# A change to a kernel

A Trainium2 kernel in raw Bass. Each change is traced through the code before it is run; then its result is given, and at the end why.

## The inputs

From the reference program:

~~~python
D_MODEL = 1024
BATCH = 1
SEQ = 256
DEPTH = 2
MIX_WIDTH = D_MODEL
POOL_WIDTH = MIX_WIDTH // 2
POOL_WINDOWS = (2, 4, 8, 16)
POOL_GROUPS = len(POOL_WINDOWS)
POOL_GC = POOL_WIDTH // POOL_GROUPS
N_HEADS = 4
QK_NOPE = 128
QK_ROPE = 64
V_HEAD = 128
QK_HEAD = QK_NOPE + QK_ROPE
MLA_WIDTH = N_HEADS * V_HEAD
Q_LORA = 384
KV_LORA = 256
ROPE_THETA = 10000.0
SOFTMAX_SCALE = 1.0 / math.sqrt(QK_HEAD)
Q_BLOCK = 128
IN_COLS = POOL_WIDTH + Q_LORA + KV_LORA + QK_ROPE
D_FF = 2816
N_SUBLAYERS = 3
EPS = 1e-6
DEPTH_2 = 1
D_MIX = D_MODEL
D_SSM = D_MIX // 2
D_ATTN = D_MIX - D_SSM
SSM_GROUP = 16
N_SSM_GROUPS = D_SSM // SSM_GROUP
SSM_STATE = 64
DT_MIN = 1e-3
DT_MAX = 1e-1
HEAD_DIM = 64
N_HEADS_2 = D_ATTN // HEAD_DIM
MOBA_BLOCK = 256
MOBA_TOPK = 3
Q_CHUNK = 16
D_FF_2 = -(-8 * D_MODEL // (3 * 256)) * 256
RMS_EPS = 1e-6
_first_inputs = second_inputs
_narrow_inputs = second_inputs
_drawn_inputs = setup_inputs
def setup_inputs(seed=0):
    out = dict(first_inputs(seed))
    for name, value in second_inputs(seed + 1).items():
        if name != "x":
            out[name + "_2"] = value
    return out
def setup_inputs(seed=0):
    import zlib
    import numpy as np
    out = dict(_drawn_inputs(seed))
    spreads = {}
    factors = {'q_a_norm': 3.371, 'ssm_a_re_2': 2.887}
    for name, (base, spread) in spreads.items():
        noise = np.random.default_rng([zlib.crc32(name.encode()), seed]).standard_normal(out[name].shape)
        drawn = base * np.exp(spread * noise) if base else spread * noise
        out[name] = __import__('jax').numpy.asarray(drawn.astype(out[name].dtype))
    for name, factor in factors.items():
        out[name] = (out[name] * factor).astype(out[name].dtype)
    return out
~~~

## The kernel

This version passes the check below. Parts that the changes do not touch are left out, as marked.

~~~python
import math
from contextlib import ExitStack
import numpy as np
import concourse.bass as bass
from concourse import mybir
F32 = mybir.dt.float32
F32R = mybir.dt.float32r
I32 = mybir.dt.int32
ALU = mybir.AluOpType
ACT = mybir.ActivationFunctionType
AX = mybir.AxisListType
P = 128
D = 1024
S = 256
TT = S // P
KC = D // P
FF = 2816
FB = FF // P
DEPTH = 2
# ... lines 20 to 23 left out
QCH, KVCH = 3, 2
# ... lines 25 to 29 left out
SPLITS = UNITS - 1
PADT = 16
# ... lines 32 to 37 stand in the diff
MASKED = -1e30
TWO_PI = 2 * math.pi
ROUND = 12582912.0
C_FREQ, C_SIGN, C_ARE, C_AIM, C_DT, C_ID = 0, 1, 2, 18, 34, 50
# ... lines 42 to 47 left out
L_ADA, L_NORM, L_PSC, L_QN, L_KVN, L_N = 0, 72, 96, 100, 103, 105
B_MIX, B_FFN, B_SSM, B_ATT, B_GLU, B_SKIP, B_FIN = 0, 8, 16, 20, 24, 28, 32
# ... lines 50 to 66 left out
        self.engine, self.sem, self.n = engine, sem, 0
    def did(self, instruction):
        instruction.then_inc(self.sem, 1)
        self.n += 1
    def settle(self):
        self.engine.wait_ge(self.sem, self.n)
    def then(self, instruction):
        self.did(instruction)
        self.settle()
def program(nc, x_in, positions, consts, cols, rows, ada, ffn_gu, ffn_dn, mix_w, mix2_w, out):
    ctx = ExitStack()
    with ctx:
        def sem(name):
            return ctx.enter_context(nc.semaphore(name))
        def bank(name):
            return ctx.enter_context(nc.psum_tensor(name, [P, 512], F32))
        def sb(stack, name, shape, dt=F32):
            return stack.enter_context(nc.sbuf_tensor(name, shape, dt))
        x = sb(ctx, "x", [P, KC, S])
        xn = sb(ctx, "xn", [P, TT, D])
        sq_x = xn[:, :, :].rearrange("p t d -> p (t d)").rearrange("p (c s) -> p c s", c=KC)
        x_tok = x[:, :, :].rearrange("p c s -> p (c s)").rearrange("p (t d) -> p t d", t=TT)
        hT = sb(ctx, "hT", [P, KC, S])
        hT_hi = sb(ctx, "hT_hi", [P, KC, S], F32R)
        hT_lo = sb(ctx, "hT_lo", [P, KC, S], F32R)
        raw_gu = sb(ctx, "raw_gu", [P, 2, 2 * KC * P])
        raw_dn = sb(ctx, "raw_dn", [P, 2, D])
        zero = sb(ctx, "zero", [P, 16], F32R)
# ... lines 95 to 98 left out
        gate_b = sb(ctx, "gate_b", [P, D])
        cst = sb(ctx, "cst", [P, C_N])
        lc = sb(ctx, "lc", [P, L_N])
        cosT = sb(ctx, "cosT", [P, S])
        sinT = sb(ctx, "sinT", [P, S])
        ones = sb(ctx, "ones", [P, P])
# ... lines 105 to 113 left out
        mag = sb(ctx, "mag", [P, ST])
        cos1 = sb(ctx, "cos1", [P, ST])
        sin1 = sb(ctx, "sin1", [P, ST])
        cre = sb(ctx, "cre", [P, ST])
        cim = sb(ctx, "cim", [P, ST])
        cz = sb(ctx, "cz", [P, 2, ST, 2, 16])
        sp = sb(ctx, "sp", [P, 8, ST])
        wpow = sp
        ident = cst[:, C_ID:C_ID + P]
        fold = cst[:, C_FOLD:C_FOLD + P]
# ... lines 124 to 137 stand in the diff
        area.close()
        rmsT = sb(ctx, "rmsT", [P, S])
        rstdT = sb(ctx, "rstdT", [P, S])
        work = ExitStack()
        pro = sb(work, "pro", [P, STAGES, D])
        work.close()
        work = ExitStack()
# ... lines 145 to 152 left out
        work = ExitStack()
# ... lines 154 to 187 left out
        prec = sb(work, "prec", [P, HEADS, 2])
        work.close()
# ... lines 190 to 209 stand in the diff
        psum2, prec2 = (sp[:, r, :].rearrange("p (t h) -> p t h", t=2) for r in (5, 6))
        work.close()
        pos_i = hT[:, 3, :].bitcast(I32)
        gu_bank = [bank("gu_bank0"), bank("gu_bank1")]
        yb = [bank(f"y_bank{n}") for n in range(4)]
        tb = [bank("t_bank0"), bank("t_bank1")]
        zb = [*gu_bank, *tb]
# ... lines 217 to 224 left out
        wg_loaded, rows_loaded, stored = sem("wg_loaded"), [sem("row_loaded0"), sem("row_loaded1")], sem("stored")
        dve_step, act_step, pool_step = sem("dve_step"), sem("act_step"), sem("pool_step")
        ones_set, c_ready, bbd_done = sem("ones_set"), sem("c_ready"), sem("bbd_done")
# ... lines 228 to 234 left out
        gu_hi_done, gu_lo_done, dn_hi_done, dn_lo_done = sem("gu_hi_done"), sem("gu_lo_done"), sem("dn_hi_done"), sem("dn_lo_done")
        gu1_hi_half = sem("gu1_hi_half")
        gu_ps, silu_done, prod_done, act_hi_done, act_done, dn_used, y_ps = (
            sem("gu_ps"), sem("silu_done"), sem("prod_done"), sem("act_hi_done"), sem("act_done"), sem("dn_used"), sem("y_ps"))
        tile_ps, tile_out, wout_done, mix_done = sem("tile_ps"), sem("tile_out"), sem("wout_done"), sem("mix_done")
        w_hi_done, w_lo_done = sem("w_hi_done"), sem("w_lo_done")
# ... lines 241 to 249 stand in the diff
            sem("sc2_ps"), sem("sm2_done"), sem("negm2_done"), sem("p2_done"), sem("pt_ps"), sem("pt_out"), sem("o_ps"), sem("o_done"),
            sem("o_rooted"), sem("on_done"), sem("ot_ps"), sem("kz_zero"))
        post_sq, post_rooted = sem("post_sq"), sem("post_rooted")
# ... lines 253 to 255 left out
        def tok(t):
            return slice(P * t, P * (t + 1))
# ... lines 258 to 291 left out
        def y_part(dc, mixer):
            if mixer or dc < 4:
                return yb[dc // 2][:, S * (dc % 2):S * (dc % 2 + 1)]
            return (*yb[2:], *tb)[dc - 4][:, 0:S]
        def ss_bank(kt):
# ... lines 297 to 302 stand in the diff
        NORMS = 3 * DEPTH
        HT_TOK = KC * (NORMS + 1)
        Y_TOK = KC * NORMS
        @block.sync
        def _(sp_):
            def load_gu(g, b):
                sp_.dma_start(raw_gu[:, b, :], ffn_gu[g]).then_inc(gu_loaded[b], 16)
            def load_dn(g, b):
                sp_.dma_start(raw_dn[:, b, :], ffn_dn[g]).then_inc(dn_loaded[b], 16)
# ... lines 312 to 319 left out
            def first_blocks(base):
                for n in (FB - 2, FB - 1):
                    next_block(base, n, n % 2)
            def units(src, at, which, used):
                for n in which:
                    if n >= RING:
                        sp_.wait_ge(*used(n - RING))
                    sp_.dma_start(ring[:, n % RING, :], src[at + n])\
                       .then_inc(unit_loaded[n % RING], 16)
# ... lines 329 to 354 left out
            for l in range(DEPTH):
# ... lines 356 to 358 left out
                units(mix_w, UNITS * l, range(RING, UNITS), mixer_used(l))
                ffn_loads(2 * FB * l + FB)
                sp_.wait_ge(gg_done, 3 * l + 3)
# ... lines 362 to 373 stand in the diff
            ffn_loads(4 * FB)
            for t in range(TT):
                for b in range(2):
                    sp_.wait_ge(x_tok_ready, 2 * TT + 2 * t + b + 1)
                    sp_.dma_start(out.rearrange("(t p) d -> p t d", p=P)[:, t, half(b)], x_tok[:, t, half(b)]).then_inc(stored, 16)
            sp_.wait_ge(stored, 16 * 2 * TT)
        @block.gpsimd
        def _(pool):
# ... lines 382 to 385 left out
            def fetch(q):
                pool.wait_ge(mod_step, q - STAGES + 1)
                pool.dma_start(stage[:, q % STAGES, :], ada[q]).then_inc(ada_loaded[q % STAGES], 16)
            for q in range(PRO, 96):
# ... lines 390 to 396 stand in the diff
            t1 = ma[:, 0, :].rearrange("p (s h) -> p s h", h=16)
            t2 = ma[:, 1, :].rearrange("p (s h) -> p s h", h=16)
            wide = [P, ST, 16]
            for r, (fr, fi, op) in enumerate(((bre, bim, ALU.subtract), (bim, bre, ALU.add))):
                step.did(pool.tensor_tensor(t1, fr, cre[:, :].unsqueeze(2).to_broadcast(wide), ALU.mult))
# ... lines 402 to 409 stand in the diff
                    step.then(pool.tensor_scalar(cz[rows_, n, :, g, :], src[rows_], sign, None, ALU.mult))
            pool.sem_inc(bbd_done, 1)
# ... lines 412 to 431 stand in the diff
                to = ss_bank(kt)
                if kt and kt % 3 != 2:
# ... lines 434 to 461 left out
            def split_unit(mixer, m):
                pe.wait_ge(w_lo_done, SPLITS * mixer + m + 1)
                return unit_home(m)
            def product(to, w):
                for c in range(KC):
                    last = passes(to, [a[:, tok(c)] for a in w], (hT_hi[:, c, :], hT_lo[:, c, :]), c == 0, c == KC - 1)
                return last
# ... lines 469 to 687 left out
            for l in range(DEPTH):
# ... lines 689 to 696 left out
                if l < DEPTH - 1:
                    pe.wait_ge(prod_done, FB * (2 * l + 2))
                    pe.wait_ge(rms_ready, 3 * l + 4)
                    for bank_ in gu_bank:
# ... lines 701 to 720 stand in the diff
                        last = passes(zb[t][:, :], (hT_hi[:, c, tok(t)], hT_lo[:, c, tok(t)]), [a[:, half(c % 2)] for a in w], c == 0, c == KC - 1)
                        if c == KC - 1:
# ... lines 723 to 752 stand in the diff
                pe.matmul(to[:, S:S + P], ident, tri, start=False, stop=True).then_inc(sc2_ps, 1)
# ... lines 754 to 806 stand in the diff
            def mix_chunk(i):
                w = split_unit(DEPTH, 16 + i)
                pe.wait_ge(mix2_done, max(2, i // 2 + 1))
                return w
            def w_out(i):
                w = mix_chunk(i)
                for t in range(TT):
# ... lines 814 to 839 stand in the diff
            w = mix_chunk(KC - 2)
# ... lines 841 to 851 left out
        def _(act):
            step = Steps(act, act_step)
            eps = tiny[:, 0:1]
# ... lines 855 to 900 left out
            def split_unit(mixer, m, n, used):
                act.wait_ge(*unit_loaded_at(mixer, n))
                if used:
                    act.wait_ge(*used)
                act.activation(unit_home(m)[0], ring[:, n % RING, :], ACT.Copy).then_inc(w_hi_done, 1)
            def split(l, m):
                split_unit(l, m, m + (m >= POOL_UNIT), split_used(l, m - SLOTS) if m >= 5 else None)
            def split2(m):
                split_unit(DEPTH, m, m, split_used2(m - SLOTS) if m >= 5 else None)
# ... lines 910 to 955 left out
                def softmax(h):
                    act.wait_ge(negm_ready, HEADS * l + h + 1)
                    for t, part_ in enumerate((slice(0, P), slice(P, P + S))):
                        act.activation(pm[:, h, part_], pm[:, h, part_], ACT.Exp, bias=negm[:, h, t:t + 1], scale=MLA_SCALE,
                                       accum_out=psum_[:, h, t:t + 1]).then_inc(p_ready, 1)
# ... lines 961 to 1027 left out
            for l in range(DEPTH):
# ... lines 1029 to 1046 left out
                else:
# ... lines 1048 to 1052 left out
                    act.wait_ge(lc_loaded, 16 * DEPTH + 16)
                table(ACT.Sqrt)
                squares(3 * l + 3)
# ... lines 1056 to 1129 stand in the diff
            table(ACT.Sqrt)
# ... lines 1131 to 1137 stand in the diff
                for t in range(TT):
                    a, b = ss[:, 2 * t:2 * t + 1], ss[:, 2 * t + 1:2 * t + 2]
                    act.wait_ge(y_ps, Y_TOK + 4 * n + 2 * t + 1)
                    act.activation(xn[:, t, half(0)], banks[2 * t][:, :], ACT.Square, accum_out=a).then_inc(post_sq, 1)
# ... lines 1142 to 1157 left out
        def _(dve):
# ... lines 1159 to 1242 left out
                def lo(n):
                    dve.wait_ge(hT_hi_done, HT_TOK + n + 1)
                    chunks = ht_step(n)
                    dve.tensor_tensor(hT_lo[:, chunks, :], hT[:, chunks, :], hT_hi[:, chunks, :].bitcast(F32), ALU.subtract).then_inc(hT_lo_done, 1)
# ... lines 1247 to 1274 left out
                def product(n):
                    b = n % 2
                    dve.wait_ge(silu_done, base + n + 1)
                    dve.tensor_tensor(prod[:, b, :], sg[:, b, :], gu_bank[b][:, S:2 * S], ALU.mult).then_inc(prod_done, 1)
# ... lines 1279 to 1325 left out
                def lo(m):
                    split(l, m, m + (m >= POOL_UNIT))
# ... lines 1328 to 1462 left out
            def rotation_tables(a, g):
                n, each = 2 ** a, min(ST, 512 // 2 ** a)
                ss_ = slice(each * g, each * (g + 1))
                wide = [P, each, n]
                e_c, e_s = ecos[:, ss_, 0:n], esin[:, ss_, 0:n]
                w_c, w_s = (wpow[:, r, ss_].unsqueeze(2).to_broadcast(wide) for r in (0, 1))
                o1, o2 = (to[:, :, :].rearrange("p a b -> p (a b)")[:, 0:each * n].rearrange("p (s n) -> p s n", n=n) for to in (ma, mb))
# ... lines 1470 to 1475 left out
            def square_rotation():
                step.did(dve.tensor_tensor(wpow[:, 2, :], wpow[:, 0, :], wpow[:, 0, :], ALU.mult))
                step.did(dve.tensor_tensor(wpow[:, 3, :], wpow[:, 1, :], wpow[:, 1, :], ALU.mult))
# ... lines 1479 to 1506 stand in the diff
                    if l == 0 and n == 0:
# ... lines 1508 to 1515 left out
            def second_beside(l):
                first = first_col("g", 3 * l + 2)
# ... lines 1518 to 1594 left out
            def lo(m):
                split(DEPTH, m, m)
            lo(3)
            for c in range(KC):
                dve.scalar_tensor_tensor(x[:, c, :], x[:, c, :], lc[:, B_FIN + c:B_FIN + c + 1], rstdT[:, :], ALU.mult, ALU.mult).then_inc(xf_ready, 1)
            lo(4)
# ... lines 1601 to 1638 stand in the diff
            for t in range(TT):
                dve.tensor_tensor(xn[:, t, 0:512].rearrange("p (h n) -> p h n", n=HD2), zb[t][:, :].rearrange("p (h n) -> p h n", n=HD2),
                                  prec2[:, t, :].unsqueeze(2).to_broadcast([P, HEADS2, HD2]), ALU.mult).then_inc(o_done, 1)
            for t in range(TT):
                dve.wait_ge(o_rooted, t + 1)
# ... lines 1644 to 1650 stand in the diff
                dve.tensor_tensor(hT_lo[:, pair, :], hT[:, pair, :], hT_hi[:, pair, :].bitcast(F32), ALU.subtract).then_inc(mix2_done, 1)
# ... lines 1652 to 1701 left out
        first = [a[f"ffn{n}_w_{kind}"][l] for l in range(DEPTH) for n in (1, 2)]
# ... lines 1703 to 1778 left out
~~~

## The check

Each version is built for the chip and then run in the instruction-level simulator with its race detector on. The run must end, and the outputs must be finite and agree with the reference within bounds. A version can fail by a data race, a semaphore race, a deadlock, NaN or inf, wrong values, a read of memory that it has not written, or a refusal by the build. The simulator fills memory that was never written with NaN and refuses most reads of bytes that still belong to an earlier tile. The race detector takes semaphore waits and drains, with what follows from them, as order. Queue order serves between TensorE's matmuls and transposes, except in the row-tile case below; on another engine it does not order a compute instruction's write after an earlier compute instruction's read, whatever the distance. It also counts as data races, when nothing orders them, two engines on one PSUM bank and 32-partition quadrant, reads included; two matmuls from different row tiles of one tiling mode into one bank and quadrant; and two Pool instructions in which different Q7 cores both read or both write the same 16 partitions, the cores being counted from each operand's start partition. A wait on an engine's compute instruction covers its earlier compute instructions. Most reads of SBUF or PSUM bytes last written under another tensor's name are refused, padding included.

## Change 1, to the kernel above

~~~diff
--- before.py
+++ after.py
@@ -32,6 +32,8 @@
 HEADS2, HD2 = 8, 64
 ST = 16
 UT = 4
+LIFT = 4
+MT = S // LIFT
 UNITS2 = 24
 RING = 3
 SLOTS = 3
@@ -124,14 +126,19 @@
         mask = cst[:, C_MASK:C_MASK + 384]
         area = ExitStack()
         stage = sb(area, "stage", [P, STAGES, D])
+        bbd = sb(area, "bbd", [P, 2, ST, 2, 16])
         area.close()
-        ecos = sb(ctx, "ecos", [P, ST, S])
-        esin = sb(ctx, "esin", [P, ST, S])
-        bbd = sb(ctx, "bbd", [P, 2, UT, 4, 2, 16])
+        bbk = sb(ctx, "bbk", [P, 2, LIFT, ST, 32])
+        czk = sb(ctx, "czk", [P, 2, LIFT + 1, ST, 32])
         area = ExitStack()
         c_row = sb(area, "c_row", [P, D])
         area.close()
         row_b = sb(ctx, "row_b", [P, D])
+        ecos = row_b[:, :].rearrange("p (s m) -> p s m", s=ST)
+        esin = cz[:, :, :, :, :].rearrange("p r s g h -> p (r s g h)").rearrange("p (s m) -> p s m", s=ST)
+        decay = gate_b[:, :].rearrange("p (s m) -> p s m", s=ST)
+        wg = bbk[:, :, :, :, :].rearrange("p r k s c -> p (r k s c)")[:, 0:UT * 512].rearrange("p (c n) -> p c n", c=UT)
+        win = raw_gu[:, :, :].rearrange("p r (u k n) -> p r u k n", u=UT, k=LIFT)
         ma = sb(ctx, "ma", [P, 2, S])
         area = ExitStack()
         mb = sb(area, "mb", [P, 2, S])
@@ -190,20 +197,16 @@
         work = ExitStack()
         u2 = sb(work, "u2", [P, UT, S])
         q2 = sb(work, "q2", [P, UT, S])
-        keys_ = ExitStack()
-        kz = sb(keys_, "kz", [P, HEADS2, S])
-        keys_.close()
-        wg = sb(work, "wg", [P, UT, 512])
+        kz = sb(work, "kz", [P, HEADS2, S])
         v2 = sb(work, "v2", [P, TT, 512])
-        bbT = sb(work, "bbT", [P, 2, UT, P])
+        near = sb(work, "near", [P, UT, LIFT, P])
         vin = sb(work, "vin", [P, 2, S])
-        ysc = sb(work, "ysc", [P, 3, 2, S])
+        ysc = sb(work, "ysc", [P, 2, S])
         mc = sb(work, "mc", [P, 2, 2, S])
-        ms = sb(work, "ms", [P, 2, 2, S])
         y2 = sb(work, "y2", [P, UT, S])
         sq2 = q2
-        pm2 = gate_b[:, 0:768].rearrange("p (h n) -> p h n", h=2)
-        pT2 = row_b[:, 0:768].rearrange("p (h n) -> p h n", h=2)
+        pm2 = xn[:, :, :].rearrange("p t d -> p (t d)")[:, 0:1536].rearrange("p (h n) -> p h n", h=4)
+        pT2 = hT[:, 0:6, :].rearrange("p c s -> p (c s)").rearrange("p (h n) -> p h n", h=4)
         sig = hT[:, 0:UT, :]
         rmax2 = sb(work, "rmax2", [P, HEADS2, 2])
         negm2 = sb(work, "negm2", [P, HEADS2, 2])
@@ -241,9 +244,9 @@
         sq_ready, lat_ss, lat_rooted, lat_done = sem("sq_ready"), sem("lat_ss"), sem("lat_rooted"), sem("lat_done")
         kr_turned, kr_ps, kr_ready, qr_ready, diff_ready = sem("kr_turned"), sem("kr_ps"), sem("kr_ready"), sem("qr_ready"), sem("diff_ready")
         sc_ps, sm_done, negm_ready, p_ready, pn_ready = sem("sc_ps"), sem("sm_done"), sem("negm_ready"), sem("p_ready"), sem("pn_ready")
-        tables_done, bb_ps, bb_done, bu_ps, bu_used, scanned, turned, states_done, c_ps, skip_done, v_used = (
-            sem("tables_done"), sem("bb_ps"), sem("bb_done"), sem("bu_ps"), sem("bu_used"), sem("scanned"), sem("turned"), sem("states_done"),
-            sem("c_ps"), sem("skip_done"), sem("v_used"))
+        lift_ready, win_ps, win_out, near_zero, near_ps, near_out, near_done, u_out = (
+            sem("lift_ready"), sem("win_ps"), sem("win_out"), sem("near_zero"), sem("near_ps"), sem("near_out"), sem("near_done"), sem("u_out"))
+        bu_ps, bu_used, states_done, c_ps, v_used = sem("bu_ps"), sem("bu_used"), sem("states_done"), sem("c_ps"), sem("v_used")
         gelu_done, glu_ps, sig_done, glu_done, sq2_done, ssm_ss, ssm_rooted, mix2_done = (
             sem("gelu_done"), sem("glu_ps"), sem("sig_done"), sem("glu_done"), sem("sq2_done"), sem("ssm_ss"), sem("ssm_rooted"), sem("mix2_done"))
         sc2_ps, sm2_done, negm2_done, p2_done, pt_ps, pt_out, o_ps, o_done, o_rooted, on_done, ot_ps, kz_zero = (
@@ -297,6 +300,8 @@
             return (tb[1] if kt % 3 == 2 else gu_bank[0])[:, 0:S]
         def bank_full(dc, mixer):
             return dc - dc % 2 + 2 if mixer or dc < 4 else dc + 1
+        def head_bank(h):
+            return (*tb, *yb[:2])[h % 4]
         HT_STEPS = (0, 1, 2, 4, 6)
         def ht_step(n):
             return slice(HT_STEPS[n], (*HT_STEPS, KC)[n + 1])
@@ -362,12 +367,20 @@
                 sp_.dma_start(lc[:, :], cols[l + 1]).then_inc(lc_loaded, 16)
                 if l == DEPTH - 1:
                     units(mix2_w, 0, range(RING), mixer2_used)
-                first_blocks(2 * FB * l + FB)
-            units(mix2_w, 0, range(RING, 19), mixer2_used)
-            sp_.wait_ge(sc2_ps, HEADS2)
+                    for n in (FB - 2, FB - 1):
+                        sp_.wait_ge(dn_lo_done, 3 * FB + n + 1)
+                        load_dn(3 * FB + n + 2, n % 2)
+                else:
+                    first_blocks(2 * FB * l + FB)
+            units(mix2_w, 0, range(RING, 8), mixer2_used)
+            sp_.wait_ge(near_ps, 1)
             for n in range(2):
                 sp_.dma_start(wg[:, 2 * n:2 * n + 2, :], mix2_w[UNITS2 + n].rearrange("p (c n) -> p c n", c=2)).then_inc(wg_loaded, 16)
-            units(mix2_w, 0, range(19, UNITS2), mixer2_used)
+            units(mix2_w, 0, range(8, 16), mixer2_used)
+            sp_.wait_ge(bu_ps, 1)
+            for n in range(2):
+                load_gu(4 * FB + n, n)
+            units(mix2_w, 0, range(16, UNITS2), mixer2_used)
             sp_.wait_ge(o_ps, HEADS2)
             for n, to in enumerate((row_b, gate_b)):
                 sp_.dma_start(to[:, :], rows[n + 1:n + 2].to_broadcast([P, D])).then_inc(rows_loaded[n], 16)
@@ -390,7 +403,7 @@
                 fetch(q)
             pool.wait_ge(prep_dve, 1)
             pool.wait_ge(masks_loaded, 16)
-            step.did(pool.memset(bbd[:, :, :, :, :, :], 0.0))
+            step.did(pool.memset(bbd[:, :, :, :, :], 0.0))
             step.then(pool.memset(cz[:, :, :, :, :], 0.0))
             bre, bim = (cst[:, c:c + 256].rearrange("p (s h) -> p s h", h=16) for c in (C_BRE, C_BIM))
             c_re, c_im = (cst[:, c:c + 256].rearrange("p (s h) -> p s h", h=16) for c in (C_CRE, C_CIM))
@@ -402,8 +415,7 @@
                 step.then(pool.tensor_tensor(t2, fi, cim[:, :].unsqueeze(2).to_broadcast(wide), ALU.mult))
                 for g in range(2):
                     rows_ = slice(64 * g, 64 * g + 64)
-                    to = bbd[rows_, r, :, :, g, :].rearrange("p u j h -> p (u j) h")
-                    step.then(pool.tensor_tensor(to, t1[rows_], t2[rows_], op))
+                    step.then(pool.tensor_tensor(bbd[rows_, r, :, g, :], t1[rows_], t2[rows_], op))
             for n, (src, sign) in enumerate(((c_re, 1.0), (c_im, -1.0))):
                 for g in range(2):
                     rows_ = slice(64 * g, 64 * g + 64)
@@ -412,20 +424,11 @@
             for q in range(96, COLS):
                 fetch(q)
             pool.wait_ge(tile_ps, TILES * DEPTH + 3)
+            pool.memset(near[:, :, :, :], 0.0).then_inc(near_zero, 1)
+            pool.wait_ge(near_zero, 1)
             for h in range(HEADS2):
                 pool.memset(kz[64 * (1 - h % 2):64 * (2 - h % 2), h, :], 0.0).then_inc(kz_zero, 1)
                 pool.wait_ge(kz_zero, h + 1)
-            pool.wait_ge(tables_done, 1)
-            for s in range(ST):
-                pool.wait_ge(scanned, s + 1)
-                if s >= 2:
-                    pool.wait_ge(c_ps, s - 1)
-                for to, table in ((mc, ecos), (ms, esin)):
-                    pool.tensor_tensor(to[:, s % 2, :, :], ysc[:, s % 3, :, :],
-                                       table[:, s, :].unsqueeze(1).to_broadcast([P, 2, S]), ALU.mult).then_inc(turned, 1)
-                pool.wait_ge(turned, 2 * s + 2)
-                pool.tensor_tensor(mc[:, s % 2, 0, :], mc[:, s % 2, 0, :], ms[:, s % 2, 1, :], ALU.subtract).then_inc(states_done, 1)
-                pool.tensor_tensor(mc[:, s % 2, 1, :], mc[:, s % 2, 1, :], ms[:, s % 2, 0, :], ALU.add).then_inc(states_done, 1)
         @block.tensor
         def _(pe):
             def sums(kt):
@@ -701,20 +704,34 @@
                         clear(bank_)
             sums_weighted()
             base = TILES * DEPTH
-            pe.wait_ge(bbd_done, 1)
+            def input_weights(which):
+                for n, u in enumerate(which):
+                    for r in range(2):
+                        for k in range(LIFT):
+                            last = pe.transpose(yb[2 * n + r][:, tok(k)], bbk[:, r, k, 4 * u:4 * u + 4, :].rearrange("p s c -> p (s c)"), ident)
+                        last.then_inc(win_ps, 1)
+            pe.wait_ge(lift_ready, 1)
             pe.wait_ge(x_ready, KC * NORMS)
-            for r in range(2):
-                for u in range(UT):
-                    last = pe.transpose(yb[2 + r][:, tok(u)], bbd[:, r, u, :, :, :].rearrange("p j g h -> p (j g h)"), ident)
-                last.then_inc(bb_ps, 1)
+            input_weights((0, 1))
             def col_tile(n):
                 if n >= 4:
-                    pe.wait_ge(tile_out, base + n - 3)
+                    pe.wait_ge(tile_out, base + (n - 3 if n < 6 else n - 1))
                 else:
                     pe.wait_ge(frms_ready, 1)
-                product(zb[n % 4][:, 0:S], split_unit(DEPTH, n)).then_inc(tile_ps, 1)
+                to = zb[n if n < 4 else n % 2]
+                product(to[:, 0:S], split_unit(DEPTH, n)).then_inc(tile_ps, 1)
+            def group(s):
+                return slice(32 * s, 32 * s + 32)
+            def near_weights():
+                pe.wait_ge(tile_out, base + 3)
+                for u in range(UT):
+                    for r in range(2):
+                        for s in range(4):
+                            last = pe.matmul(tb[0][group(s), P * u:P * (u + 1)], bbk[:, r, 0, 4 * u + s, :], czk[:, r, 0:LIFT, 4 * u + s, :],
+                                             start=r == 0, stop=r == 1)
+                last.then_inc(near_ps, 1)
             def value_unit(m):
-                pe.wait_ge(tile_out, base + 10)
+                pe.wait_ge(tile_out, base + 12)
                 w = split_unit(DEPTH, 12 + m)
                 for c in (2 * m, 2 * m + 1):
                     for t in range(TT):
@@ -723,30 +740,43 @@
                             last.then_inc(tile_ps, 1)
                 if m < 3:
                     last.then_inc(v_used, 1)
-            def inputs(s):
-                u, rows_ = s // 4, slice(32 * (s % 4), 32 * (s % 4) + 32)
-                if s >= 2:
-                    pe.wait_ge(bu_used, 2 * (s - 1))
+            def inputs():
+                pe.wait_ge(win_out, 2 * UT)
+                pe.wait_ge(u_out, UT)
+                for u in range(UT):
+                    for r in range(2):
+                        for j in range(LIFT):
+                            for s in range(4):
+                                last = pe.matmul(yb[s][:, P * u + MT * r:P * u + MT * (r + 1)], win[group(s), r, u, LIFT - 1 - j, :],
+                                                 u2[group(s), u, MT * j:MT * (j + 1)], start=j == 0, stop=j == LIFT - 1)
+                last.then_inc(bu_ps, 1)
+            def outputs(u):
+                to = tb[u % 2]
+                if u == 0:
+                    pe.wait_ge(near_done, UT)
+                    pe.wait_ge(tile_out, base + 4)
+                elif u >= 2:
+                    pe.wait_ge(gelu_done, u - 1)
+                pe.matmul(to[:, 0:S], zero[:, 0:1].to_broadcast([P, P]), zero[:, 0:1].to_broadcast([P, S]), start=True, stop=False)
+                for lag in range(1, LIFT):
+                    pe.matmul(to[:, MT * lag:S], near[:, u, lag, :], u2[:, u, 0:S - MT * lag], start=False, stop=False)
+                pe.wait_ge(states_done, 2 * u + 2)
                 for r in range(2):
-                    last = pe.matmul(yb[s % 2][:, S * r:S * (r + 1)], bbT[rows_, r, u, :], u2[rows_, u, :], start=True, stop=True)
-                last.then_inc(bu_ps, 1)
-            def outputs(s):
-                u, rows_ = s // 4, slice(32 * (s % 4), 32 * (s % 4) + 32)
-                to = yb[2 + u % 2][rows_, 0:S]
-                if s % 4 == 0 and u >= 2:
-                    pe.wait_ge(skip_done, u - 1)
-                for r in range(2):
-                    pe.wait_ge(states_done, 2 * s + r + 1)
-                    last = pe.matmul(to, cz[:, r, s, :, :].rearrange("p g h -> p (g h)"), mc[:, s % 2, r, :], start=r == 0, stop=r == 1)
+                    for j in range(LIFT):
+                        for s in range(4):
+                            pe.matmul(to[group(s), MT * j + 1:MT * (j + 1)], czk[:, r, j + 1, 4 * u + s, :], mc[:, u % 2, r, MT * s:MT * (s + 1) - 1], start=False, stop=False)
+                last = pe.matmul(to[:, 0:S], near[:, u, 0, :], u2[:, u, :], start=False, stop=True)
                 last.then_inc(c_ps, 1)
             tri = mask[:, 0:P]
             def scores(h):
                 if h == 0:
                     pe.wait_ge(tile_out, base + 12)
                     pe.wait_ge(kz_zero, HEADS2)
-                elif h >= 2:
-                    pe.wait_ge(pt_out, h - 1)
-                to = zb[2 + h % 2]
+                    pe.wait_ge(gelu_done, UT)
+                    pe.wait_ge(bu_used, 8 * UT)
+                elif h >= 4:
+                    pe.wait_ge(pt_out, h - 3)
+                to = head_bank(h)
                 pe.matmul(to[:, 0:P], q2[:, h // 2, tok(0)], kz[:, h, 0:P], start=True, stop=False)
                 pe.matmul(to[:, 0:P], ident, tri, start=False, stop=True)
                 pe.matmul(to[:, P:P + S], q2[:, h // 2, tok(1)], kz[:, h, :], start=True, stop=False)
@@ -754,53 +784,67 @@
             def turn2(h):
                 pe.wait_ge(p2_done, 2 * h + 2)
                 for c in range(3):
-                    last = pe.transpose(zb[2 + h % 2][:, tok(c)], pm2[:, h % 2, tok(c)], ident)
+                    last = pe.transpose(head_bank(h)[:, tok(c)], pm2[:, h % 4, tok(c)], ident)
                 last.then_inc(pt_ps, 1)
             def head_out2(h):
                 pe.wait_ge(pt_out, h + 1)
                 pe.wait_ge(tile_out, base + 14)
                 cols_ = slice(HD2 * h, HD2 * (h + 1))
-                pe.matmul(zb[0][:, cols_], pT2[:, h % 2, 0:P], v2[:, 0, cols_], start=True, stop=True)
-                pe.matmul(zb[1][:, cols_], pT2[:, h % 2, P:S], v2[:, 0, cols_], start=True, stop=False)
-                pe.matmul(zb[1][:, cols_], pT2[:, h % 2, S:S + P], v2[:, 1, cols_], start=False, stop=True).then_inc(o_ps, 1)
+                pe.matmul(zb[0][:, cols_], pT2[:, h % 4, 0:P], v2[:, 0, cols_], start=True, stop=True)
+                pe.matmul(zb[1][:, cols_], pT2[:, h % 4, P:S], v2[:, 0, cols_], start=True, stop=False)
+                pe.matmul(zb[1][:, cols_], pT2[:, h % 4, S:S + P], v2[:, 1, cols_], start=False, stop=True).then_inc(o_ps, 1)
             tiles = [(zb[n][:, 0:S], split_unit(DEPTH, n)) for n in range(3)]
             by_chunk(NORMS, [(to, lambda c, w=w: [a[:, tok(c)] for a in w], True, True, tile_ps) for to, w in tiles])
+            pe.wait_ge(win_out, 4)
+            input_weights((2, 3))
             col_tile(3)
-            pe.wait_ge(bb_done, 2)
+            pe.wait_ge(win_out, 2 * UT)
             for c in range(KC):
                 pe.wait_ge(xf_ready, c + 1)
                 for t in range(TT):
                     last = pe.transpose(yb[2 * t + c // 4][:, tok(c % 4)], x[:, c, tok(t)], ident)
             last.then_inc(xf_ps, 1)
             col_tile(4)
-            pe.wait_ge(tile_out, base + 4)
+            near_weights()
             pe.wait_ge(x_tok_copied, 4)
-            inputs(0)
-            inputs(1)
-            for s in range(ST):
-                if s < 7:
-                    col_tile(5 + s)
-                elif s < 11:
-                    value_unit(s - 7)
-                if s >= 1:
-                    outputs(s - 1)
-                if s + 2 < ST:
-                    inputs(s + 2)
-                for stage, first in ((head_out2, 11), (turn2, 10), (scores, 8)):
-                    if s >= first and (s - first) % 2 == 0:
-                        stage(s - first)
-                        stage(s - first + 1)
-            outputs(ST - 1)
-            for stage in (turn2, head_out2):
-                stage(HEADS2 - 2)
-                stage(HEADS2 - 1)
-            pe.wait_ge(wg_loaded, 32)
-            pe.wait_ge(bu_used, 2 * ST)
-            def glu(e, c):
-                pe.wait_ge(gelu_done, c + 1)
-                last = pe.matmul(yb[e][:, 0:S], wg[:, c, tok(e)], y2[:, c, :], start=c == 0, stop=c == UT - 1)
-                if c == UT - 1:
-                    last.then_inc(glu_ps, 1)
+            inputs()
+            for n in range(5, 9):
+                col_tile(n)
+            outputs(0)
+            col_tile(9)
+            outputs(1)
+            col_tile(10)
+            col_tile(11)
+            outputs(2)
+            for m in range(4):
+                value_unit(m)
+                if m == 1:
+                    outputs(3)
+            def glu(e):
+                if e == 0:
+                    pe.wait_ge(wg_loaded, 32)
+                for c in range(UT):
+                    last = pe.matmul(yb[2 + e // 2][:, S * (e % 2):S * (e % 2 + 1)], wg[:, c, tok(e)], y2[:, c, :], start=c == 0, stop=c == UT - 1)
+                last.then_inc(glu_ps, 1)
+            def pair(stage, p):
+                stage(2 * p)
+                stage(2 * p + 1)
+            pair(scores, 0)
+            pair(scores, 1)
+            glu(0)
+            pair(turn2, 0)
+            glu(1)
+            pair(scores, 2)
+            pair(head_out2, 0)
+            pair(turn2, 1)
+            glu(2)
+            pair(scores, 3)
+            pair(head_out2, 1)
+            pair(turn2, 2)
+            glu(3)
+            pair(head_out2, 2)
+            pair(turn2, 3)
+            pair(head_out2, 3)
             def w_out_part(i, w, t, b):
                 c = (UT + i) % KC
                 return passes(zb[2 * t + b][:, :], (hT_hi[:, c, tok(t)], hT_lo[:, c, tok(t)]), [a[:, half(b)] for a in w], i == 0, i == KC - 1)
@@ -814,26 +858,17 @@
                     for b in range(2):
                         last = w_out_part(i, w, t, b)
                 last.then_inc(wout_done, 1)
-            for c in range(2):
-                for e in range(2):
-                    glu(e, c)
             for t in range(TT):
                 pe.wait_ge(on_done, t + 1)
                 for c in range(4):
                     last = pe.transpose(tb[c // 2][:, S * (c % 2) + P * t:S * (c % 2) + P * (t + 1)], xn[:, t, 512 + P * c:512 + P * (c + 1)], ident)
                     if t == TT - 1 and c % 2:
                         last.then_inc(ot_ps, 1)
-            for c in (2, 3):
-                for e in range(2):
-                    glu(e, c)
-            for e in (2, 3):
-                for c in range(UT):
-                    glu(e, c)
             w_out(0)
             w_out(1)
             pe.wait_ge(sq2_done, UT)
             for c in range(UT):
-                last = pe.matmul(yb[2][:, 0:S], ones[:, :], sq2[:, c, :], start=c == 0, stop=c == UT - 1)
+                last = pe.matmul(yb[0][:, 0:S], ones[:, :], sq2[:, c, :], start=c == 0, stop=c == UT - 1)
             last.then_inc(ssm_ss, 1)
             for i in range(2, KC - 2):
                 w_out(i)
@@ -1056,74 +1091,104 @@
                 root(3 * l + 3)
                 if l < DEPTH - 1:
                     shifted(3 * l + 3)
+            def input_weights(n):
+                act.wait_ge(win_ps, n + 1)
+                act.activation(win[:, n % 2, n // 2, :, :].rearrange("p k n -> p (k n)"), yb[n % 4][:, :], ACT.Copy).then_inc(win_out, 1)
+            act.wait_ge(gu_lo_done, 4 * FB)
+            input_weights(0)
+            input_weights(1)
             act.wait_ge(fms_ready, 1)
             act.activation(ma[:, 1, :], ma[:, 0, :], ACT.Sqrt, bias=eps, scale=1.0 / D).then_inc(frms_ready, 1)
+            input_weights(2)
+            input_weights(3)
             for c in range(KC):
                 act.wait_ge(t_ready, KC * NORMS + c + 1)
                 act.activation(hT_hi[:, c, :], hT[:, c, :], ACT.Copy).then_inc(hT_hi_done, 1)
-            for r in range(2):
-                act.wait_ge(bb_ps, r + 1)
-                act.activation(bbT[:, r, :, :], yb[2 + r][:, :], ACT.Copy).then_inc(bb_done, 1)
             split2(3)
             def tokens_out(n):
                 act.wait_ge(xf_ps, 1)
                 act.activation(x_tok[:, n // 2, half(n % 2)], yb[n][:, :], ACT.Copy).then_inc(x_tok_copied, 1)
+            def by_place(a):
+                return a.rearrange("p (m j) -> p j m", j=LIFT)
             base = TILES * DEPTH
+            split2(4)
             for n in range(12):
                 act.wait_ge(tile_ps, base + n + 1)
-                src = zb[n % 4]
-                if n < 8:
-                    last = act.activation((u2 if n < 4 else q2)[:, n % 4, :], src[:, 0:S], ACT.Copy)
+                src = zb[n if n < 4 else n % 2]
+                if n < 4:
+                    act.activation(u2[:, n, :].rearrange("p (j m) -> p j m", j=LIFT), by_place(src[:, 0:S]), ACT.Copy).then_inc(u_out, 1)
+                    act.wait_ge(u_out, n + 1)
+                    act.sem_inc(tile_out, 1)
+                elif n < 8:
+                    act.activation(q2[:, n % 4, :], src[:, 0:S], ACT.Copy).then_inc(tile_out, 1)
                 else:
                     for h in (2 * (n - 8), 2 * (n - 8) + 1):
                         rows_ = slice(64 * (h % 2), 64 * (h % 2) + 64)
                         last = act.activation(kz[rows_, h, :], src[rows_, 0:S], ACT.Copy)
                         if h % 2 == 0:
                             step.did(last)
-                last.then_inc(tile_out, 1)
+                    last.then_inc(tile_out, 1)
+                if n == 2:
+                    for q in range(4, 2 * UT):
+                        input_weights(q)
                 if n == 3:
                     tokens_out(0)
                     tokens_out(1)
-                split2(n + SLOTS + 1)
+                if n == 4:
+                    act.wait_ge(near_zero, 1)
+                    act.wait_ge(near_ps, 1)
+                    for s in range(4):
+                        rows_ = slice(32 * s, 32 * s + 32)
+                        act.activation(near[rows_, :, :, rows_].rearrange("p u k c -> p (u k) c"),
+                                       tb[0][rows_, :].rearrange("p (n c) -> p n c", c=32), ACT.Copy).then_inc(near_out, 1)
+                if 0 < n < 11:
+                    split2(n + SLOTS + 1)
             def gelu(u):
-                act.wait_ge(skip_done, u + 1)
-                act.activation(y2[:, u, :], y2[:, u, :], ACT.Gelu_apprx_tanh).then_inc(gelu_done, 1)
+                act.wait_ge(c_ps, u + 1)
+                act.activation(by_place(y2[:, u, :]), tb[u % 2][:, 0:S].rearrange("p (j m) -> p j m", j=LIFT), ACT.Gelu_apprx_tanh).then_inc(gelu_done, 1)
             def softmax(h):
                 act.wait_ge(negm2_done, h + 1)
                 for t, part_ in enumerate((slice(0, P), slice(P, P + S))):
-                    act.activation(pm2[:, h % 2, part_], zb[2 + h % 2][:, part_], ACT.Exp, bias=negm2[:, h, t:t + 1], scale=HD2 ** -0.5,
+                    act.activation(pm2[:, h % 4, part_], head_bank(h)[:, part_], ACT.Exp, bias=negm2[:, h, t:t + 1], scale=HD2 ** -0.5,
                                    accum_out=psum2[:, t, h:h + 1]).then_inc(p2_done, 1)
             def turned_out(h):
                 act.wait_ge(pt_ps, h + 1)
-                if h >= 2:
-                    act.wait_ge(o_ps, h - 1)
-                act.activation(pT2[:, h % 2, :], zb[2 + h % 2][:, 0:384], ACT.Copy).then_inc(pt_out, 1)
+                if h >= 4:
+                    act.wait_ge(o_ps, h - 3)
+                act.activation(pT2[:, h % 4, :], head_bank(h)[:, 0:384], ACT.Copy).then_inc(pt_out, 1)
+            def pair(stage, p):
+                stage(2 * p)
+                stage(2 * p + 1)
             gelu(0)
             gelu(1)
+            split2(15)
+            gelu(2)
+            gelu(3)
             table(ACT.Exp)
-            for pair in range(HEADS2 // 2):
-                softmax(2 * pair)
-                softmax(2 * pair + 1)
-                turned_out(2 * pair)
-                turned_out(2 * pair + 1)
-                if pair == 0:
-                    split2(16)
-                    for t in range(TT):
-                        act.wait_ge(tile_ps, base + 13 + t)
-                        act.activation(v2[:, t, :], zb[t][:, :], ACT.Copy).then_inc(tile_out, 1)
-                    split2(17)
+            for t in range(TT):
+                act.wait_ge(tile_ps, base + 13 + t)
+                act.activation(v2[:, t, :], zb[t][:, :], ACT.Copy).then_inc(tile_out, 1)
+            split2(16)
+            pair(softmax, 0)
+            pair(softmax, 1)
+            pair(turned_out, 0)
+            split2(17)
+            pair(softmax, 2)
+            pair(turned_out, 1)
+            pair(softmax, 3)
+            pair(turned_out, 2)
+            pair(turned_out, 3)
             split2(18)
             table(ACT.Sqrt)
             for t in range(TT):
                 act.wait_ge(o_done, t + 1)
                 step.then(act.activation(xn[:, t, 512:1024], xn[:, t, 0:512], ACT.Square, accum_out=ss[:, t:t + 1]))
                 act.activation(rms[:, t:t + 1], ss[:, t:t + 1], ACT.Sqrt, bias=eps, scale=1.0 / 512).then_inc(o_rooted, 1)
-            gelu(2)
-            gelu(3)
             table(ACT.Sigmoid)
+            act.wait_ge(glu_ps, UT)
+            act.wait_ge(o_ps, HEADS2)
             for e in range(UT):
-                act.wait_ge(glu_ps, e + 1)
-                act.activation(sig[:, e, :], yb[e][:, 0:S], ACT.Sigmoid, bias=lc[:, B_GLU + e:B_GLU + e + 1]).then_inc(sig_done, 1)
+                act.activation(sig[:, e, :], yb[2 + e // 2][:, S * (e % 2):S * (e % 2 + 1)], ACT.Sigmoid, bias=lc[:, B_GLU + e:B_GLU + e + 1]).then_inc(sig_done, 1)
             for e in range(UT):
                 act.wait_ge(glu_done, e + 1)
                 act.activation(sq2[:, e, :], sig[:, e, :], ACT.Square).then_inc(sq2_done, 1)
@@ -1131,7 +1196,7 @@
             split2(19)
             split2(20)
             act.wait_ge(ssm_ss, 1)
-            act.activation(rmsT[:, :], yb[2][:, 0:S], ACT.Sqrt, bias=eps, scale=1.0 / 512).then_inc(ssm_rooted, 1)
+            act.activation(rmsT[:, :], yb[0][:, 0:S], ACT.Sqrt, bias=eps, scale=1.0 / 512).then_inc(ssm_rooted, 1)
             for m in (21, 22, 23):
                 split2(m)
             def post_norm(n, banks):
@@ -1479,28 +1544,64 @@
                 step.then(dve.tensor_tensor(wpow[:, 4, :], wpow[:, 0, :], wpow[:, 1, :], ALU.mult))
                 step.did(dve.tensor_tensor(wpow[:, 0, :], wpow[:, 2, :], wpow[:, 3, :], ALU.subtract))
                 step.then(dve.tensor_tensor(wpow[:, 1, :], wpow[:, 4, :], wpow[:, 4, :], ALU.add))
-            def start_tables():
+            lam = sp[:, 5:7, :]
+            decay4 = sp[:, 7, :]
+            def start_lift():
                 summing.settle()
                 dve.wait_ge(bbd_done, 1)
+                for r in range(2):
+                    step.did(dve.tensor_copy(bbk[:, r, 0, :, :], bbd[:, r, :, :, :].rearrange("p s g h -> p s (g h)")))
+                step.did(dve.tensor_tensor(lam[:, 0, :], mag[:, :], cos1[:, :], ALU.mult))
+                step.did(dve.tensor_tensor(lam[:, 1, :], mag[:, :], sin1[:, :], ALU.mult))
+                step.then(dve.tensor_tensor(decay4, mag[:, :], mag[:, :], ALU.mult))
+                step.then(dve.tensor_tensor(decay4, decay4, decay4, ALU.mult))
+            def start_c():
+                for r in range(2):
+                    step.did(dve.tensor_copy(czk[:, r, 0, :, :], cz[:, r, :, :, :].rearrange("p s g h -> p s (g h)")))
+                step.settle()
+            def next_power(a, k, sign):
+                wide = [P, ST, 32]
+                o1, o2 = (to[:, :, :].rearrange("p a b -> p (a b)").rearrange("p (s c) -> p s c", s=ST) for to in (ma, mb))
+                re, im = (lam[:, r, :].unsqueeze(2).to_broadcast(wide) for r in range(2))
+                step.did(dve.tensor_tensor(o1, a[:, 0, k - 1, :, :], re, ALU.mult))
+                step.then(dve.tensor_tensor(o2, a[:, 1, k - 1, :, :], im, ALU.mult))
+                step.then(dve.tensor_tensor(a[:, 0, k, :, :], o1, o2, ALU.subtract if sign > 0 else ALU.add))
+                step.did(dve.tensor_tensor(o1, a[:, 1, k - 1, :, :], re, ALU.mult))
+                step.then(dve.tensor_tensor(o2, a[:, 0, k - 1, :, :], im, ALU.mult))
+                step.then(dve.tensor_tensor(a[:, 1, k, :, :], o1, o2, ALU.add if sign > 0 else ALU.subtract))
+            def start_tables():
                 step.did(dve.memset(ecos[:, :, 0:1], 1.0))
                 step.did(dve.memset(esin[:, :, 0:1], 0.0))
                 step.did(dve.tensor_copy(wpow[:, 0, :], cos1[:, :]))
                 step.then(dve.tensor_copy(wpow[:, 1, :], sin1[:, :]))
+                square_rotation()
+                square_rotation()
+            def decays():
+                step.did(dve.memset(decay[:, :, 0:1], 0.0))
+                dve.tensor_copy(decay[:, :, 1:MT], decay4.unsqueeze(2).to_broadcast([P, ST, MT - 1])).then_inc(lift_ready, 1)
+            def level(a):
+                rotation_tables(a, 0)
+                if a < 5:
+                    square_rotation()
             def tables(n):
                 if n == 0:
+                    start_lift()
+                elif n < 4:
+                    next_power(bbk, n, 1)
+                elif n < 8:
+                    if n == 4:
+                        start_c()
+                    next_power(czk, n - 3, -1)
+                elif n == 8:
                     start_tables()
-                if n < 4:
-                    for a in (2 * n, 2 * n + 1) if n < 2 else (n + 2,):
-                        rotation_tables(a, 0)
-                        square_rotation()
-                elif n < 6:
-                    rotation_tables(6, n - 4)
-                    if n == 5:
-                        square_rotation()
-                elif n < 10:
-                    rotation_tables(7, n - 6)
-                    if n == 9:
-                        dve.sem_inc(tables_done, 1)
+                elif n == 9:
+                    level(0)
+                    level(1)
+                elif n < 14:
+                    level(n - 8)
+                elif n == 14:
+                    step.settle()
+                    decays()
             def first_beside(l):
                 first = first_col("g", 3 * l)
                 def beside(n):
@@ -1601,38 +1702,57 @@
             dve.wait_ge(xf_ps, 1)
             for n in (2, 3):
                 dve.tensor_copy(x_tok[:, n // 2, half(n % 2)], yb[n][:, :]).then_inc(x_tok_copied, 1)
-            def skip(u):
-                dve.wait_ge(c_ps, 4 * u + 4)
-                dve.scalar_tensor_tensor(y2[:, u, :], u2[:, u, :], lc[:, B_SKIP + u:B_SKIP + u + 1], yb[2 + u % 2][:, 0:S],
-                                         ALU.mult, ALU.add).then_inc(skip_done, 1)
             def maxima(h):
                 dve.wait_ge(sc2_ps, h + 1)
-                step.did(dve.reduce_max(rmax2[:, h, 0:1], zb[2 + h % 2][:, 0:P], axis=AX.X))
-                step.then(dve.reduce_max(rmax2[:, h, 1:2], zb[2 + h % 2][:, P:P + S], axis=AX.X))
+                step.did(dve.reduce_max(rmax2[:, h, 0:1], head_bank(h)[:, 0:P], axis=AX.X))
+                step.then(dve.reduce_max(rmax2[:, h, 1:2], head_bank(h)[:, P:P + S], axis=AX.X))
                 dve.tensor_scalar(negm2[:, h, :], rmax2[:, h, :], -HD2 ** -0.5, None, ALU.mult).then_inc(negm2_done, 1)
-            for s in range(ST):
-                if s < 13:
-                    lo(5 + s)
-                dve.wait_ge(bu_ps, s + 1)
-                bu = yb[s % 2][:, :].rearrange("p (r n) -> p r n", r=2)
-                for to, table in ((ma, ecos), (mb, esin)):
-                    dve.tensor_tensor(to[:, :, :], bu, table[:, s, :].unsqueeze(1).to_broadcast([P, 2, S]), ALU.mult).then_inc(bu_used, 1)
-                dve.wait_ge(bu_used, 2 * s + 2)
+            def near_skip():
+                for u in range(UT):
+                    dve.wait_ge(near_out, 4)
+                    dve.scalar_tensor_tensor(near[:, u, 0, :], ident, lc[:, B_SKIP + u:B_SKIP + u + 1], near[:, u, 0, :], ALU.mult, ALU.add).then_inc(near_done, 1)
+            def scan(u):
+                dve.wait_ge(bu_ps, 1)
+                for s in range(4):
+                    bu = yb[s][:, P * u:P * (u + 1)].rearrange("p (r n) -> p r n", r=2)
+                    for to, table in ((ma, ecos), (mb, esin)):
+                        dve.tensor_tensor(to[:, :, MT * s:MT * (s + 1)], bu, table[:, 4 * u + s, :].unsqueeze(1).to_broadcast([P, 2, MT]), ALU.mult).then_inc(bu_used, 1)
+                dve.wait_ge(bu_used, 8 * (u + 1))
                 step.did(dve.tensor_tensor(vin[:, 0, :], ma[:, 0, :], mb[:, 1, :], ALU.add))
                 step.then(dve.tensor_tensor(vin[:, 1, :], ma[:, 1, :], mb[:, 0, :], ALU.subtract))
-                if s >= 3:
-                    dve.wait_ge(turned, 2 * (s - 2))
+                size = decay[:, 4 * u:4 * u + 4, :].rearrange("p s m -> p (s m)")
                 for r in range(2):
-                    last = dve.tensor_tensor_scan(ysc[:, s % 3, r, :], mag[:, s:s + 1].to_broadcast([P, S]), vin[:, r, :], 0.0, ALU.mult, ALU.add)
-                    if r == 0:
-                        step.did(last)
-                last.then_inc(scanned, 1)
-                if s % 4 == 1 and s > 4:
-                    skip(s // 4 - 1)
-                if s in (10, 12, 14, 15):
-                    h = 2 * (10, 12, 14, 15).index(s)
-                    maxima(h)
-                    maxima(h + 1)
+                    step.did(dve.tensor_tensor_scan(ysc[:, r, :], size, vin[:, r, :], 0.0, ALU.mult, ALU.add))
+                step.settle()
+                for to, table in ((ma, ecos), (mb, esin)):
+                    turn = table[:, 4 * u:4 * u + 4, :].rearrange("p s m -> p (s m)").unsqueeze(1).to_broadcast([P, 2, S])
+                    step.did(dve.tensor_tensor(to[:, :, :], ysc[:, :, :], turn, ALU.mult))
+                step.settle()
+                if u >= 2:
+                    dve.wait_ge(c_ps, u - 1)
+                dve.tensor_tensor(mc[:, u % 2, 0, :], ma[:, 0, :], mb[:, 1, :], ALU.subtract).then_inc(states_done, 1)
+                dve.tensor_tensor(mc[:, u % 2, 1, :], ma[:, 1, :], mb[:, 0, :], ALU.add).then_inc(states_done, 1)
+                dve.wait_ge(states_done, 2 * u + 2)
+            lo(5)
+            lo(6)
+            scan(0)
+            near_skip()
+            lo(7)
+            lo(8)
+            scan(1)
+            lo(9)
+            lo(10)
+            scan(2)
+            lo(11)
+            lo(12)
+            scan(3)
+            for m in range(13, 17):
+                lo(m)
+            for h in range(4):
+                maxima(h)
+            lo(17)
+            for h in range(4, HEADS2):
+                maxima(h)
             dve.wait_ge(p2_done, 2 * HEADS2)
             step.then(dve.reciprocal(prec2[:, :, :], psum2[:, :, :]))
             dve.wait_ge(o_ps, HEADS2)
@@ -1644,7 +1764,6 @@
                 step.then(dve.reciprocal(rstd[:, t:t + 1], rms[:, t:t + 1]))
                 dve.tensor_scalar(xn[:, t, 512:1024], xn[:, t, 0:512], rstd[:, t:t + 1], None, ALU.mult).then_inc(on_done, 1)
             lo(18)
-            skip(UT - 1)
             def mix_halves(c):
                 pair = slice(c, c + 2)
                 step.then(dve.tensor_copy(hT_hi[:, pair, :], hT[:, pair, :]))
~~~

### Trace

1. The hunks, in order.
   - Constants: `LIFT=4`, `MT=64`.
   - SBUF: `bbd` moves into the `stage` area. `bbk` and `czk` replace the large tables. `ecos`, `esin`, `decay`, `wg` and `win` become views of `row_b`, `cz`, `gate_b`, `bbk` and `raw_gu`.
   - Work buffers: `kz` stays, `near` replaces `bbT`, `ysc` shrinks, `ms` goes, `pm2` moves to `xn` and `pT2` to `hT`.
   - Semaphores: the lift, window, near and `u_out` set is new. `head_bank` is added.
   - Sync: dn prefetch only; `wg` after `near_ps`; gu after `bu_ps`.
   - Pool: `bbd` with one dimension fewer, `near` memset, state turning removed.
   - PE: window transposes, near weights, lifted inputs and outputs, four-bank heads, `glu` in `yb[2:]`, `ssm_ss` in `yb[0]`.
   - ACT and DVE: matching copies, gelu, softmax order, powers, decays and scans.

2. Space. Old `ecos`+`esin`+`bbd` is 16384+16384+4096 = 36864 bytes. New `bbk`+`czk` is 16384+20480 = 36864. In the work area `near` adds 4096, `ysc` gives back 4096 and `ms` gives back 4096. The total does not grow.

3. Is `bbd` overwritten before it is read? `STAGES` is left out. `start_lift` keeps `summing.settle()` and `wait_ge(bbd_done, 1)`, then writes in this area only `bbk[:, r, 0]` at bytes 0..2047 and 8192..10239. `czk` is written from `tables(4)` on. With eight stages `bbd` begins at 32768, clear of `bbk`. The unseen constant leaves a small residue.

4. Do `esin` writes destroy `cz` early? `start_c` copies both halves of `cz` to `czk[:, r, 0]` and settles. The `esin` memset comes at `tables(8)`. PE now reads `czk` only. This closes. How far the hidden caller runs `tables(n)`, and whether `row_b` or `gate_b` is busy then, stands in left-out lines.

5. Arithmetic of the lift.
   - `next_power` with sign 1 gives (re·re − im·im, im·re + re·im) for `bbk`. For `czk`, stored as (c_re, −c_im), sign −1 gives ADD for the real part and SUBTRACT for the negated imaginary part, which is right.
   - The rotation is squared twice before level 0, so it starts at four steps. Levels 0..5 fill 64 columns, each with `16 * 2**a <= 512` scratch elements.
   - `decay` is mag⁴ with a 0 at each 64-column start, so one 256-column scan restarts for each s.
   - State m takes power `LIFT-1-j`. Output place j adds `czk[j+1]` times state m−1 through columns `MT*j+1..MT*(j+1)` against 63 states, and lags 1..3 go through `near`. The skip sits on the lag-0 diagonal through `ident`. The sum is the original recurrence.

6. `win` overlays `raw_gu`. ACT waits `gu_lo_done, 4*FB`, and sync no longer prefetches gu for this layer: it loads dn 4FB and 4FB+1 only. `load_gu(4*FB+n, n)` follows `bu_ps`, signalled by the last input matmul. TensorE matmuls complete in order, so all `win` reads are done.

7. Window banks. First trip: n=0..3 go to `yb[0..3]`. The second group waits `win_out, 4` and reuses the same banks. The x transposes wait `win_out, 8`. ACT performs 4..7 at loop n=2, after tile 2, whose `by_chunk` precedes the PE wait. No cycle.

8. Near weights use `tb[0]` after `tile_out, base+3`, so tile 2 is evacuated. Each s has its own output quadrant with full K, so there is no row-tile conflict. Each `start` clears bits for its bank and quadrant, but the earlier u pair is already complete. Who writes the off-diagonal of `near`? Pool's memset, and ACT waits `near_zero` before copying. DVE waits `near_out, 4`, and `outputs(0)` waits `near_done, 4`.

9. `inputs()` has K=32 row tiles. Could two row tiles share a bank? Tile s writes only `yb[s]`, so each bank sees one row tile. Each (u,r) group closes at j=3 before the next starts. `x_tok_copied, 4` clears the old readers.

10. Outputs. The zero matmul with `start=True` clears the bank and writes 256 columns; every later matmul has `start=False`, the narrow ones on column quadrants. u=2 waits `gelu_done, 1` for `tb[0]`, and u=3 waits 2 for `tb[1]`. The Trainium skill's PSUM page says a matmul without `first_mm` adds where the bit is set, which this uses.

11. DVE hazards in `scan`. `ma`/`mb` are rewritten after `step.then` on `vin`. `ysc` is settled before its product. The `mc` writes follow a settle and `c_ps, u-1`. The closing `states_done, 2u+2` wait protects `ma` for the next u. Last trip u=3: `c_ps, 2`, issued before `outputs(3)`. Good.

12. Deadlock walk of units and ring.
    - Sync holds unit 8 for `near_ps`; ACT splits unit 8 at n=4, after its own `near_ps` wait. Unit 16 waits `bu_ps`, long satisfied.
    - Middle trip n=8: `split2(12)` needs tile 9, which needs `outputs(0)` and `lo(9)`; DVE reaches `lo(9)` after `scan(1)`.
    - Late: `split2(15)` follows `gelu(1)` and needs value unit 0, which follows `outputs(2)`, needing `gelu_done, 1` and `scan(2)`. `value_unit(1)` needs `lo(13)` after `scan(3)`, which needs `c_ps, 2`. No cycle. `split_used2` itself is left out.

13. Tile banks: tiles 4, 6, 8, 10 use `zb[0]`. Tile 6 waits `base+5`, which is tile 4's evacuation; tile 11 waits `base+10`, tile 9's. The manual `sem_inc(tile_out)` follows its `u_out` wait, so it signals completed data.

14. Heads. `scores(0)` waits `gelu_done, 4` and `bu_used, 32`, freeing `tb` and `yb`. `scores(4)` waits `pt_out, 1`, and `softmax(4)` inherits it for `pm2` slot 0. `turned_out(4)` waits `o_ps, 1`. ACT does softmax 4,5, turned 2,3, softmax 6,7; PE does scores 4,5, outs 0,1, turns 2,3, scores 6,7. Each dependency points backward. `sig` over `pT2` waits `o_ps, 8`; DVE writes `xn` after `o_ps, 8`.

15. `wg` overlays `bbk[r=0]`. Its last readers are the transposes and near matmuls, and sync waits `near_ps`. `glu` writes `yb[2]`, `yb[3]` after `bu_used`; `sig` waits all four. `yb[0]` for `ssm_ss` was last read by `turned_out(6)`, covered by `head_out2(6)`. The rows DMA over `ecos` and `decay` waits `o_ps, 8`, which implies every scan is finished through `gelu_done`.

16. Operand legality: GpSimd touches SBUF only, and fp32 PSUM starts are element-aligned. The near matmul has a [128, 4, 32] moving view against 128 output columns, equal counts; the Trainium skill does not say whether the builder compares shapes.

17. Weighing. No certain fault was found. The riskiest new access is the gu DMA over `win`, closed by `sp_.wait_ge(bu_ps, 1)`. Residual doubt lies in the hidden caller of `tables` and in the near matmul's operand shape. The forecast is a pass.

Verdict before the run: it passes the check (chance of passing: 77 in 100).

### Result

The version passed the check. It also gave the right result on a Trainium2 chip.

## Why change 1 passed

A near version deadlocked:

~~~text
DeadlockException: Deadlock detected!
simulate(): machine quiescent with 62 timeline(s) still parked — deadlock:
  core 0 I-10038: parked on SemWait { wait: SyncWait { sync_type: semaphore, id: 232, ant_name: Some("pt_out"), wait_mode: sem_ge_imm, wait_value: Some(3), wait_reg: None }, receive_overhead_ns: 29 }
  core 0 I-13227: parked on SemWait { wait: SyncWait { sync_type: semaphore, id: 229, ant_name: Some("negm2_done"), wait_mode: sem_ge_imm, wait_value: Some(5), wait_reg: None }, receive_overhead_ns: 8 }
[cut]
~~~

From that version to this one:

~~~diff
--- before.py
+++ after.py
@@ -1173,8 +1173,8 @@
             pair(softmax, 1)
             pair(turned_out, 0)
+            split2(17)
             pair(softmax, 2)
             pair(turned_out, 1)
             pair(softmax, 3)
-            split2(17)
             pair(turned_out, 2)
             pair(turned_out, 3)
~~~

The place most easily broken is the ACT order around unit 17. DVE runs `lo(17)` before `for h in range(4, HEADS2):` / `maxima(h)`. ACT's `softmax(4)` waits `negm2_done` for 5, which `maxima(4)` supplies. `lo(17)` subtracts the high half, so it needs ACT's `split2(17)`; its exact wait is in left-out lines. ACT issues its instructions in order, so `split2(17)` must stand before `pair(softmax, 2)`. Here it does. Its own slot wait is for unit 14, which `value_unit(2)` uses before any `scores`.

The near version had `split2(17)` after `pair(softmax, 3)`. ACT then stops in `softmax(4)`, which matches the message's `negm2_done`, `Some(5)`. DVE likely stays in `lo(17)`; its line is not among those printed. PE has passed `scores(4)` and `scores(5)`, `head_out2(0)` and `head_out2(1)`, `turn2(2)` and `turn2(3)`, and `glu(2)`. It stops at `scores(6)`, whose `pe.wait_ge(pt_out, h - 3)` asks for 3, matching `pt_out`, `Some(3)`. PE is a follower: the cycle is between ACT and DVE. The rule comes from the code's issue orders and the message. The near version on a chip: not run.

The trace in hindsight. The forecast was right, but the deciding risk was not tested. Step 12 follows the splits through `split2(15)` and `lo(13)`, then says "No cycle". Step 14 gives the softmax and turn orders without `split2(17)` on ACT or `lo(17)` on DVE, so "Each dependency points backward" holds here but leaves out the pair that deadlocked the near version. The recounts agree: 36864 bytes old and new, `bu_used` 32, `pt_out` 1 for `scores(4)`. Step 3 assumed eight stages; steps 4 and 12 leaned on the left-out caller of `tables` and on `split_used2`. The pass settles, for the simulator, the doubts over that caller and the near matmul's [128, 4, 32] operand; the chip run gave the right result too.

To carry over. When a change reorders split copies among softmax stages on one engine, check for every unit that its high-half copy is issued before any wait that the low-half engine can satisfy only after its own step for that unit. Carry the walk through the last unit among the softmax stages, here 17.
